# A change to a kernel

A Trainium2 kernel in Tile. Each change is traced through the code before it is run; then its result is given, and at the end why.

## The inputs

From the reference program:

~~~python
D_MODEL = 1024
BATCH = 1
SEQ = 2048
DEPTH = 2
HEAD_DIM = 64
ROT_DIM = HEAD_DIM // 4
ROPE_THETA = 500000.0
BLK = 128
DSW_HEADS = 8
DSW_WIDTH = DSW_HEADS * HEAD_DIM
DSW_PATTERNS = ((128, 1), (512, 4), (2048, 16))
DIFF_HEADS = 4
DIFF_QK_WIDTH = DIFF_HEADS * 2 * HEAD_DIM
DIFF_V_DIM = 2 * HEAD_DIM
DIFF_WIDTH = DIFF_HEADS * DIFF_V_DIM
ATT_SPLITS = (DSW_WIDTH, DSW_WIDTH, DSW_WIDTH, DSW_WIDTH,
              DIFF_QK_WIDTH, DIFF_QK_WIDTH, DIFF_WIDTH, DIFF_WIDTH)
ATT_IN = sum(ATT_SPLITS)
ATT_OUT_IN = DSW_WIDTH + DIFF_WIDTH
SGU_WIDTH = 2 * D_MODEL
SGU_GROUPS = 8
SGU_CHUNK = 128
SGU_IN = 3 * SGU_WIDTH
N_EVEN = (DEPTH + 1) // 2
N_ODD = DEPTH // 2
RMS_EPS = 1e-6
LN_EPS = 1e-5
NEG_INF = -1e30
kernel_name = "hybrid_dilated_diff_sgu_trunk"
_drawn_inputs = setup_inputs
def setup_inputs(seed: int = 0) -> dict:
    key = jax.random.key(seed)
    ks = jax.random.split(key, 20)
    nrm = jax.random.normal
    f32 = jnp.float32
    D = D_MODEL
    return {
        "x": nrm(ks[0], (BATCH, SEQ, D), f32),
        "att_norm": 1.0 + 0.02 * nrm(ks[1], (N_EVEN, D), f32),
        "att_w_in": nrm(ks[2], (N_EVEN, D, ATT_IN), f32) * D ** -0.5,
        "dsw_q_norm": 1.0 + 0.02 * nrm(ks[3], (N_EVEN, HEAD_DIM), f32),
        "dsw_k_norm": 1.0 + 0.02 * nrm(ks[4], (N_EVEN, HEAD_DIM), f32),
        "diff_q_norm": 1.0 + 0.02 * nrm(ks[5], (N_EVEN, HEAD_DIM), f32),
        "diff_k_norm": 1.0 + 0.02 * nrm(ks[6], (N_EVEN, HEAD_DIM), f32),
        "diff_lam_q1": 0.1 * nrm(ks[7], (N_EVEN, HEAD_DIM), f32),
        "diff_lam_k1": 0.1 * nrm(ks[8], (N_EVEN, HEAD_DIM), f32),
        "diff_lam_q2": 0.1 * nrm(ks[9], (N_EVEN, HEAD_DIM), f32),
        "diff_lam_k2": 0.1 * nrm(ks[10], (N_EVEN, HEAD_DIM), f32),
        "diff_subln": 1.0 + 0.02 * nrm(ks[11], (N_EVEN, DIFF_V_DIM), f32),
        "att_w_out": nrm(ks[12], (N_EVEN, ATT_OUT_IN, D), f32) * ATT_OUT_IN ** -0.5,
        "sgu_norm": 1.0 + 0.02 * nrm(ks[13], (N_ODD, D), f32),
        "sgu_w_in": nrm(ks[14], (N_ODD, D, SGU_IN), f32) * D ** -0.5,
        "sgu_ln_g": 1.0 + 0.02 * nrm(ks[15], (N_ODD, SGU_WIDTH), f32),
        "sgu_ln_b": 0.02 * nrm(ks[16], (N_ODD, SGU_WIDTH), f32),
        "sgu_w_s": nrm(ks[17], (N_ODD, SGU_GROUPS, SGU_CHUNK, SGU_CHUNK), f32) * SGU_CHUNK ** -0.5,
        "sgu_b_s": 1.0 + 0.1 * nrm(ks[18], (N_ODD, SGU_GROUPS, SGU_CHUNK), f32),
        "sgu_w_out": nrm(ks[19], (N_ODD, SGU_WIDTH, D), f32) * SGU_WIDTH ** -0.5,
    }
def setup_inputs(seed=0):
    import zlib
    import numpy as np
    out = dict(_drawn_inputs(seed))
    spreads = {}
    factors = {'att_norm': 3.384,
     'dsw_q_norm': 8.0,
     'dsw_k_norm': 8.0,
     'diff_q_norm': 7.192,
     'diff_k_norm': 7.098,
     'diff_lam_q1': 179.712,
     'diff_lam_k1': 34.912,
     'diff_lam_q2': 8.0,
     'diff_lam_k2': 8.0,
     'diff_subln': 7.424,
     'sgu_norm': 4.128,
     'sgu_ln_g': 63.322,
     'sgu_ln_b': 66.206,
     'sgu_b_s': 9.525}
    for name, (base, spread) in spreads.items():
        noise = np.random.default_rng([zlib.crc32(name.encode()), seed]).standard_normal(out[name].shape)
        drawn = base * np.exp(spread * noise) if base else spread * noise
        out[name] = __import__('jax').numpy.asarray(drawn.astype(out[name].dtype))
    for name, factor in factors.items():
        out[name] = (out[name] * factor).astype(out[name].dtype)
    return out
~~~

## The kernel

This version passes the check below. Parts that the changes do not touch are left out, as marked.

~~~python
import math
from contextlib import ExitStack
import concourse.bass as bass
import concourse.tile as tile
from concourse import mybir
from concourse.masks import make_identity
F32 = mybir.dt.float32
F32R = mybir.dt.float32r
I32 = mybir.dt.int32
AF = mybir.ActivationFunctionType
OP = mybir.AluOpType
AX = mybir.AxisListType
PSUM = bass.MemoryType.PSUM
DRAM = bass.MemoryType.DRAM
P = 128
D = 1024
S = 2048
NB = S // P
DC = D // P
HD = 64
ATT_IN = 4096
SW = 2048
SGU_IN = 3 * SW
SG = 8
RMS_EPS = 1e-6
LN_EPS = 1e-5
NEG = -1e30
# ... lines 28 to 33 stand in the diff
    return bass.AP(tensor=ap.tensor, offset=ap.offset, ap=[[0, P], [1, n]])
def _trunk(tc, a, out):
    nc = tc.nc
    V, A, T, G = nc.vector, nc.scalar, nc.tensor, nc.gpsimd
    with ExitStack() as top:
        cst = top.enter_context(tc.tile_pool(name="cst", bufs=1))
        dram = top.enter_context(tc.tile_pool(name="dram", bufs=1, space=DRAM))
        ident = cst.tile([P, P], F32, name="ident")
        make_identity(nc, ident)
        def rsqrt(pool, out_, ss, scale, eps, n):
            v = pool.tile([P, n], F32, name="rs_v", tag=f"rsv{n}", bufs=2)
            t = pool.tile([P, n], F32, name="rs_t", tag=f"rst{n}", bufs=2)
            V.tensor_scalar(v, ss, scale, eps, op0=OP.mult, op1=OP.add)
            V.tensor_scalar(out_.bitcast(I32), v.bitcast(I32), 1, None, op0=OP.logical_shift_right)
            V.tensor_scalar(out_.bitcast(I32), out_.bitcast(I32), -1.0, RSQRT_SEED, op0=OP.mult, op1=OP.add)
            V.tensor_scalar(v, v, -0.5, None, op0=OP.mult)
            for _ in range(3):
                V.tensor_mul(t, out_, out_)
                V.tensor_mul(t, t, v)
                V.scalar_tensor_tensor(out_, t, 1.5, out_, op0=OP.add, op1=OP.mult)
        def split(hi, lo, src, act=True):
            A.copy(hi, src)
            V.tensor_sub(lo, src, hi.bitcast(F32))
        hT_s = [dram.tile([2, P, D], F32, name=f"hT_{b}") for b in range(NB)]
        qk_s = [dram.tile([NB, P, 256], F32, name=f"qk_{c}") for c in range(8)]
# ... lines 59 to 64 stand in the diff
            def b8(name, shape, dt=F32):
                return w1.tile(shape, dt, name=name, tag="b8", bufs=5)
            gx = b8("gx", [P, D])
            nc.sync.dma_start(gx, _row_bcast(a["att_norm"], D))
            base = b8("rope", [P, 2, NB, 16])
            nc.sync.dma_start(base, a["rope"])
            gains = w1.tile([P, 4, 16], F32, name="gains")
            for i, nme in enumerate(("dsw_q_norm", "dsw_k_norm", "diff_q_norm", "diff_k_norm")):
                nc.sync.dma_start(gains[:, i], _row_bcast(a[nme], 16))
            tabs = w1.tile([P, 2, 2, NB, 2, 16], F32, name="tabs")
            for i in range(4):
                k, j = i // 2, i % 2
                gb = gains[:, i, None, :].to_broadcast([P, NB, 16])
                V.tensor_mul(tabs[:, k, 0, :, j], base[:, 0], gb)
                for s in range(2):
                    gs = gains[:, i, None, 8 - 8 * s:16 - 8 * s].to_broadcast([P, NB, 8])
# ... lines 81 to 89 left out
            for nme, (gq, gk) in (("dsw", ("dsw_q_norm", "dsw_k_norm")), ("diff", ("diff_q_norm", "diff_k_norm"))):
                cq = w1.tile([P, 2], F32, name=f"gc_{nme}")
                for hf in range(2):
                    for j, ap in enumerate((a[gq], a[gk])):
                        nc.sync.dma_start(cq[64 * hf:64 * hf + 64, j:j + 1],
                                          bass.AP(tensor=ap.tensor, offset=ap.offset, ap=[[1, 64], [1, 1]]))
                gcl = w1.tile([P, 1], F32, name=f"gcol_{nme}")
# ... lines 97 to 99 left out
                gcol.append(gcl)
# ... lines 101 to 114 left out
            def prep(b):
                xt = b8("xt", [P, D])
                nc.sync.dma_start(xt, a["x"][b * P:(b + 1) * P])
                ss = w1.tile([P, 1], F32, name="ss", tag="ss", bufs=2)
                sq = b8("sqx", [P, D])
                A.activation(sq, xt, AF.Square, accum_out=ss)
                rs = w1.tile([P, 1], F32, name="rs", tag="rs", bufs=2)
                rsqrt(w1, rs, ss, 1.0 / D, RMS_EPS, 1)
                V.scalar_tensor_tensor(xt, xt, rs, gx, op0=OP.mult, op1=OP.mult)
                hT = w1.tile([P, 2, DC, P], F32R, name="hT", tag="hT", bufs=HT_BUFS)
                for q in range(2):
                    pt = ps.tile([P, 4, P], F32, name="ptx", tag="ptq", bufs=1)
                    for i in range(4):
                        T.transpose(pt[:, i], xt[:, (4 * q + i) * P:(4 * q + i + 1) * P], ident)
                    split(hT[:, 0, 4 * q:4 * q + 4], hT[:, 1, 4 * q:4 * q + 4], pt)
                G.dma_start(hT_s[b].rearrange("s p e -> p s e"), hT.rearrange("p s c t -> p s (c t)").bitcast(F32))
                return hT
            def load_w(c):
                got = []
                for dc in range(DC):
                    raw = w1.tile([P, 512], F32, name="wr", tag="wr", bufs=2)
                    nc.sync.dma_start(raw, a["att_w_in"][c, P * dc:P * dc + P])
                    hi = w1.tile([P, 512], F32R, name="wh", tag="wh", bufs=W_BUFS)
                    lo = w1.tile([P, 512], F32R, name="wl", tag="wl", bufs=W_BUFS)
                    split(hi, lo, raw)
                    got.append((hi, lo))
                return got
            def norm_rope(raw, c, b):
                r4 = raw.rearrange("p b (g d) -> p (b g) d", d=HD)
                sq = w1.tile([P, 8, HD], F32, name="sqk", tag="sqk", bufs=1)
                A.activation(sq, r4, AF.Square)
                ss = w1.tile([P, 8], F32, name="ss8", tag="ss8", bufs=2)
                V.tensor_reduce(ss, sq, axis=AX.X, op=OP.add)
                rs = w1.tile([P, 8], F32, name="rs8", tag="rs8", bufs=2)
                rsqrt(w1, rs, ss, 1.0 / HD, RMS_EPS, 8)
                V.tensor_mul(r4, r4, rs[:, :, None].to_broadcast([P, 8, HD]))
                t1 = w1.tile([P, 2, 2, 2, 16], F32, name="t1", tag="t1", bufs=1)
                t2 = w1.tile([P, 2, 2, 2, 16], F32, name="t2", tag="t2", bufs=1)
                for i in range(2):
                    rot = raw[:, i].rearrange("p (k h d) -> p k h d", k=2, h=2)[:, :, :, 0:16]
                    ta, tb = (tabs[:, c // 4, j, b + i, :, None, :] for j in range(2))
                    V.tensor_mul(t1[:, i], rot, ta.to_broadcast([P, 2, 2, 16]))
                    for s in range(2):
                        V.tensor_mul(t2[:, i, :, :, 8 * s:8 * s + 8], rot[:, :, :, 8 - 8 * s:16 - 8 * s],
                                     tb[:, :, :, 8 * s:8 * s + 8].to_broadcast([P, 2, 2, 8]))
                V.tensor_add(r4[:, :, 0:16], t1.rearrange("p b k h d -> p (b k h) d"),
# ... lines 161 to 171 stand in the diff
                    pm = ps.tile([P, 512], F32, name="pm", tag="pm", bufs=2)
                    for dc in range(DC):
                        T.matmul(pm, hT[:, 0, dc], w[dc][0], start=dc == 0, stop=False)
                        T.matmul(pm, hT[:, 0, dc], w[dc][1], start=False, stop=False)
                        T.matmul(pm, hT[:, 1, dc], w[dc][0], start=False, stop=dc == DC - 1)
                    if b % 2 == 0:
                        raw = w1.tile([P, 2, 256], F32, name="raw", tag="raw", bufs=2)
                        vg = w1.tile([P, 2, 2, P], F32, name="vg", tag="vg", bufs=2)
                    A.copy(raw[:, b % 2], pm[:, 0:256])
                    A.copy(vg[:, b % 2, 0], pm[:, 256:384])
                    gt = vg[:, b % 2, 1]
                    A.activation(gt, pm[:, 384:512], AF.Tanh, scale=0.5)
                    V.scalar_tensor_tensor(gt, gt, 1.0, pm[:, 384:512], op0=OP.add, op1=OP.mult)
                    yield
                    if b % 2:
                        G.dma_start(vg_s[c][P * (b - 1):P * (b + 1)].rearrange("(b p) e -> p b e", p=P),
                                    vg.rearrange("p b k e -> p b (k e)"))
                        norm_rope(raw, c, b - 1)
            def build(c, i):
                gc = gcol[c // 4]
                qs = w1.tile([P, S], F32R, name="qs", tag="qs", bufs=2)
                kh = w1.tile([P, S], F32R, name="kh", tag="kh", bufs=2)
                kl = w1.tile([P, S], F32R, name="kl", tag="kl", bufs=2)
                for hf in range(2):
                    for isk in (1, 0):
                        rows = w1.tile([P, 8, 2, HD], F32, name="rows", tag="rows", bufs=2)
                        for d in range(2):
                            nc.sync.dma_start(rows[:, :, d], qk_s[c][8 * hf:8 * hf + 8, :, P * isk + HD * i:P * isk + HD * i + HD]
                                              .rearrange("b p e -> p b e"))
                        for q in range(2):
                            sl = slice(1024 * hf + 512 * q, 1024 * hf + 512 * q + 512)
                            pt = ps.tile([P, 512], F32, name="ptq", tag="ptq", bufs=1)
                            for j in range(4):
                                T.transpose(pt[:, P * j:P * j + P],
                                            rows[:, 4 * q + j].rearrange("p d e -> p (d e)"), ident)
                            if isk:
                                ko = [z[:, sl].rearrange("p (b r n) -> p b n r", b=4, r=4) for z in (kh, kl)]
                                split(ko[0], ko[1], pt.rearrange("p (b n r) -> p b n r", b=4, r=4))
                            else:
                                A.activation(qs[:, sl], pt, AF.Copy, scale=gc)
                                V.scalar_tensor_tensor(qs[64:, sl], pt[64:], gc[64:], qs[64:, sl].bitcast(F32),
                                                       op0=OP.mult, op1=OP.subtract)
                return qs, kh, kl
            def operands(unit, pat, n):
# ... lines 216 to 219 left out
                if pat == 1:
                    bb, r = n // 4, n % 4
                    lo = max(4 * bb - 4, 0)
                    rk = [z.rearrange("p (b r n) -> p r b n", b=NB, r=4)[:, r, lo:4 * bb + 4] for z in (kh, kl)]
                    return qs[:, 512 * bb + r:512 * bb + 512:4], rk, P if bb == 0 else 2 * P
                rk = [z.rearrange("p (b r n u) -> p r u b n", b=NB, r=4, u=4)[:, n % 4, n // 4] for z in (kh, kl)]
                return qs[:, n::16], rk, P
            def dsw_head(c, i, unit, vt):
# ... lines 228 to 231 left out
                for pat in (1, 0, 2):
                    for t0 in range(0, NB, 4):
                        um = u3[:, t0:t0 + 4] if pat == 2 else w1.tile([P, 4, 66], F32, name="um", tag="um", bufs=2)
                        pu = ps.tile([P, 4, 65], F32, name="pu", tag="pu", bufs=1)
                        for g0 in range(t0, t0 + 4, 2):
# ... lines 237 to 266 left out
                            for t in range(2):
                                nk = ws[t] // P
                                for k in range(nk):
                                    vb = g0 + t - (1, 4, 0)[pat] * (nk - 1 - k)
                                    T.matmul(pu[:, g0 - t0 + t], pTs[:, t, P * k:P * k + P],
                                             vt[pat][:, vb, 65 * i:65 * i + 65], start=k == 0, stop=k == nk - 1)
                        A.copy(um[:, :, 0:65], pu)
                        yield
                        if pat == 0:
                            G.dma_start(u_s[0][h][P * t0:P * t0 + 512].rearrange("(b p) e -> p b e", p=P), um)
                        elif pat == 1:
                            G.dma_start(u_s[1][h][P * t0:P * t0 + 512].rearrange("(p r) e -> p r e", r=4), um)
                u12 = b8("u12", [P, 2, NB, 66])
                for p in range(2):
                    nc.sync.dma_start(u12[:, p], u_s[p][h].rearrange("(p r) e -> p r e", r=NB))
                us = [u12[:, 0], u12[:, 1], u3]
                lc, vc = (0, slice(1, 65)) if i == 0 else (64, slice(0, 64))
                dm = w1.tile([P, 3, NB], F32, name="dm", tag="dm", bufs=2)
                mx = w1.tile([P, NB], F32, name="mx", tag="mx", bufs=2)
                lw = w1.tile([P, 3, NB], F32, name="lw", tag="lw", bufs=2)
                V.tensor_tensor(mx, us[0][:, :, 65], us[1][:, :, 65], op=OP.min)
                V.tensor_tensor(mx, mx, us[2][:, :, 65], op=OP.min)
                for p in range(3):
                    V.tensor_sub(dm[:, p], mx, us[p][:, :, 65])
                A.activation(dm, dm, AF.Exp)
                for p in range(3):
                    V.tensor_mul(lw[:, p], dm[:, p], us[p][:, :, lc])
                V.tensor_add(lw[:, 0], lw[:, 0], lw[:, 1])
                V.tensor_add(lw[:, 0], lw[:, 0], lw[:, 2])
                V.reciprocal(lw[:, 1], lw[:, 0])
                for p in range(3):
                    V.scalar_tensor_tensor(dm[:, p], dm[:, p], 0.5, lw[:, 1], op0=OP.mult, op1=OP.mult)
                    V.tensor_mul(us[p][:, :, vc], us[p][:, :, vc], dm[:, p, :, None].to_broadcast([P, NB, HD]))
                    if p:
                        V.tensor_add(us[0][:, :, vc], us[0][:, :, vc], us[p][:, :, vc])
                o = us[0][:, :, vc]
# ... lines 303 to 309 stand in the diff
                    nc.sync.dma_start(v[32 * r:32 * r + 32], z[r])
            def dsw_unit(c):
                vt = {}
                for pat in (1, 0, 2):
                    v = b8("vt", [P, NB, 130])
                    G.memset(v[:, :, 0::129], 1.0)
                    if pat == 0:
                        load_v(v[:, :, 1:129], c)
                    elif pat == 1:
# ... lines 319 to 321 left out
                    else:
                        nc.sync.dma_start(v[:, :, 1:129], vg_s[c][:, 0:P].rearrange("(q r) e -> q r e", r=NB))
                    vt[pat] = v
                for i in range(2):
                    u = build(c, i)
                    yield
                    yield from dsw_head(c, i, u, vt)
            def diff_unit(c):
                units = []
                for i in range(2):
                    units.append(build(c, i))
                    yield
                v = b8("vd", [P, NB, P])
                load_v(v, c)
                for i in range(NB):
                    if i % 4 == 0:
                        od = w1.tile([P, 4, P], F32, name="od", tag="od", bufs=2)
                        ss = w1.tile([P, 4], F32, name="ssd", tag="ssd", bufs=2)
                    L = P * (i + 1)
                    pr, ll = [], []
                    for qs, kh, kl in units:
# ... lines 343 to 346 left out
                        for k in range(nch):
# ... lines 348 to 350 left out
                            T.matmul(s_ps[:, :w], lq, kh[:, 512 * k:512 * k + w], start=True, stop=False)
                            T.matmul(s_ps[:, :w], lq, kl[:, 512 * k:512 * k + w], start=False, stop=True)
                            msk = md[:, 512 - w:] if k == nch - 1 else md[:, 0:1].to_broadcast([P, w])
                            V.tensor_tensor_reduce(sm[:, 512 * k:512 * k + w], s_ps[:, :w], msk, -0.125,
                                                   1e38 if k == 0 else nm[:, k - 1:k], OP.add, OP.min,
                                                   nm[:, k:k + 1])
                        A.activation(sm[:, :L], sm[:, :L], AF.Exp, bias=nm[:, nch - 1:nch], scale=-1.0,
                                     accum_out=lsum)
                        pr.append(sm)
                        ll.append(lsum)
                    cf = w1.tile([P, 1], F32, name="cf", tag="cf", bufs=2)
                    V.reciprocal(cf, ll[1])
                    V.tensor_scalar(cf, cf, ll[0], neglam, op0=OP.mult, op1=OP.mult)
                    V.scalar_tensor_tensor(pr[0][:, :L], pr[1][:, :L], cf, pr[0][:, :L], op0=OP.mult, op1=OP.add)
                    r0 = w1.tile([P, 1], F32, name="r0", tag="r0", bufs=2)
                    V.reciprocal(r0, ll[0])
                    po = ps.tile([P, P], F32, name="po", tag="pu", bufs=1)
                    for k4 in range(0, i + 1, 4):
                        n = min(4, i + 1 - k4)
                        pT = ps.tile([P, 4, P], F32, name="pTd", tag="pT", bufs=2)
                        for k in range(n):
                            T.transpose(pT[:, k], pr[0][:, P * (k4 + k):P * (k4 + k) + P], ident)
                        pTs = w1.tile([P, 4, P], F32, name="pTds", tag="pTs", bufs=3)
                        A.copy(pTs[:, :n], pT[:, :n])
                        for k in range(n):
                            T.matmul(po, pTs[:, k], v[:, k4 + k], start=k4 + k == 0, stop=k4 + k == i)
                    yield i + 1
                    V.tensor_scalar(od[:, i % 4], po, r0, None, op0=OP.mult)
                    sq = w1.tile([P, P], F32, name="sqd", tag="sqk", bufs=1)
                    A.activation(sq, od[:, i % 4], AF.Square, accum_out=ss[:, i % 4:i % 4 + 1])
                    if i % 4 == 3:
                        rs = w1.tile([P, 4], F32, name="rsd", tag="rsd", bufs=2)
                        rsqrt(w1, rs, ss, 1.0 / P, RMS_EPS, 4)
                        gt = w1.tile([P, 4, P], F32, name="gtd", tag="gtd", bufs=2)
                        rows = slice(P * (i - 3), P * (i + 1))
                        nc.sync.dma_start(gt, vg_s[c][rows, P:2 * P].rearrange("(b p) e -> p b e", p=P))
# ... lines 387 to 472 stand in the diff
                for q in range(0, kc, n):
                    raw = w1.tile([P, n, w], F32, name="wr", tag="wr", bufs=2)
                    nc.sync.dma_start(raw, src[:, q:q + n, c0:c0 + w])
                    hi = w1.tile([P, n, w], F32R, name="wh", tag="wh", bufs=6)
                    lo = w1.tile([P, n, w], F32R, name="wl", tag="wl", bufs=6)
# ... lines 478 to 539 stand in the diff
                        th = w1.tile([P, 512], F32, name="th", tag="ge", bufs=2)
# ... lines 541 to 552 stand in the diff
                        for n in range(2):
# ... lines 554 to 562 stand in the diff
def _host_constants():
    import numpy as np
    f = np.float32
    pos = np.arange(S, dtype=f)
    inv = f(1) / (f(500000.0) ** (np.arange(0, 16, 2, dtype=f) / f(16)))
    ang = pos[:, None] * inv[None]
    c, s = np.cos(ang), np.sin(ang)
    rope = np.stack([np.concatenate([c, c], 1), np.concatenate([-s, s], 1)], 0)
    rope = np.ascontiguousarray(rope.reshape(2, NB, P, 16).transpose(2, 0, 1, 3)).astype(f)
    q = np.arange(P)
# ... lines 573 to 578 left out
    return {"rope": rope, "mask1": band(pi1), "mask2": band(col),
            "tri": (q[:, None] <= q[None, :]).astype(f)}
def _unit_columns(w):
    return w.reshape(D, 2, 4, 4, P).transpose(1, 3, 0, 2, 4).reshape(8, D, 512)
def kernel(**inputs):
    import numpy as np
    import concourse.bacc as bacc
    from concourse.bass_utils import run_bass_kernel_spmd
    z = {k: np.asarray(v) for k, v in inputs.items()}
    arr = {
        "x": z["x"][0], "att_norm": z["att_norm"], "att_w_in": _unit_columns(z["att_w_in"][0]),
        "att_w_out": z["att_w_out"][0], "sgu_norm": z["sgu_norm"], "sgu_w_in": z["sgu_w_in"][0],
        "sgu_ln_g": z["sgu_ln_g"], "sgu_ln_b": z["sgu_ln_b"], "sgu_w_out": z["sgu_w_out"][0],
        "w_sT": z["sgu_w_s"][0].transpose(2, 0, 1), "b_sT": z["sgu_b_s"][0].T,
# ... lines 593 to 608 left out
~~~

## The check

Each version is built for the chip and then run in the instruction-level simulator with its race detector on. The run must end, and the outputs must be finite and agree with the reference within bounds. A version can fail by a data race, a semaphore race, a deadlock, NaN or inf, wrong values, a read of memory that it has not written, or a refusal by the build. The simulator fills memory that was never written with NaN and refuses most reads of bytes that still belong to an earlier tile. Tile gives a tile its slot at its first write; tiles of one tag take their slots in the order in which the code first writes them, while other ready work may be reordered; a deadlock over slots is found when the kernel is built.

## Change 1, to the kernel above

~~~diff
--- before.py
+++ after.py
@@ -28,6 +28,8 @@
 LAM_INIT = 0.8 - 0.6 * math.exp(-0.3 * 0)
 UNITS = (4, 0, 5, 1, 6, 2, 7, 3)
 HT_BUFS = 2
+LEAD = 4
+VS_BUFS = 2
 W_BUFS = 9
 RSQRT_SEED = float(0x5F3759DF)
 def _row_bcast(ap, n):
@@ -59,6 +61,9 @@
         vg_s = [dram.tile([S, 256], F32, name=f"vg_{c}") for c in range(8)]
         u_s = [[dram.tile([S, 66], F32, name=f"u{p}_{h}") for h in range(8)] for p in range(2)]
         y_s = dram.tile([S, D], F32, name="y_s")
+        yT_s = [dram.tile([2, P, D], F32, name=f"yT_{b}") for b in range(NB)]
+        x1p_s = [dram.tile([P, D], F32, name=f"x1p_{b}") for b in range(NB)]
+        ycol = {c: P * n for n, c in enumerate(UNITS)}
         with ExitStack() as st:
             w1 = st.enter_context(tc.tile_pool(name="A_w", bufs=1))
             ps = st.enter_context(tc.tile_pool(name="A_ps", bufs=1, space=PSUM))
@@ -161,11 +166,13 @@
                              t2.rearrange("p b k h d -> p (b k h) d"))
                 G.dma_start(qk_s[c][b:b + 2].rearrange("b p e -> p b e"), raw)
             def project(c):
+                first = c == UNITS[0]
+                nxt = prep(0) if first else None
                 w = load_w(c)
                 raw = None
                 for b in range(NB):
-                    if c == UNITS[0]:
-                        hT = prep(b)
+                    if first:
+                        hT, nxt = nxt, prep(b + 1) if b + 1 < NB else None
                     else:
                         hT = w1.tile([P, 2, DC, P], F32R, name="hT", tag="hT", bufs=HT_BUFS)
                         nc.sync.dma_start(hT.rearrange("p s c t -> p s (c t)").bitcast(F32), hT_s[b].rearrange("s p e -> p s e"))
@@ -303,7 +310,7 @@
                 gt = w1.tile([P, NB, HD], F32, name="gt", tag="gt", bufs=1)
                 nc.sync.dma_start(gt, vg_s[c][:, P + HD * i:P + HD * i + HD].rearrange("(p r) e -> p r e", r=NB))
                 V.tensor_mul(gt, gt, o)
-                G.dma_start(y_s[:, P * c + HD * i:P * c + HD * i + HD].rearrange("(p r) e -> p r e", r=NB), gt)
+                G.dma_start(y_s[:, ycol[c] + HD * i:ycol[c] + HD * i + HD].rearrange("(p r) e -> p r e", r=NB), gt)
             def load_v(v, c):
                 z = vg_s[c][:, 0:P].rearrange("(b n r) e -> r n b e", n=32, r=4)
                 for r in range(4):
@@ -387,86 +394,67 @@
                         V.tensor_mul(gt, gt, sg[:, None, :].to_broadcast([P, 4, P]))
                         V.tensor_mul(od, od, rs[:, :, None].to_broadcast([P, 4, P]))
                         V.tensor_mul(od, od, gt)
-                        G.dma_start(y_s[rows, P * c:P * c + P].rearrange("(b p) e -> p b e", p=P), od)
-            for _ in project(UNITS[0]):
-                pass
+                        G.dma_start(y_s[rows, ycol[c]:ycol[c] + P].rearrange("(b p) e -> p b e", p=P), od)
+            def out_partial():
+                for n in range(2):
+                    es = slice(512 * n, 512 * n + 512)
+                    w = []
+                    for c in UNITS[:7]:
+                        raw = w1.tile([P, 512], F32, name="wr", tag="wr", bufs=2)
+                        nc.sync.dma_start(raw, a["att_w_out"][P * c:P * c + P, es])
+                        hi = w1.tile([P, 512], F32R, name="wh", tag="wh", bufs=W_BUFS)
+                        lo = w1.tile([P, 512], F32R, name="wl", tag="wl", bufs=W_BUFS)
+                        split(hi, lo, raw)
+                        w.append((hi, lo))
+                    for b in range(NB):
+                        yT = w1.tile([P, 2, DC, P], F32R, name="yT", tag="hT", bufs=HT_BUFS)
+                        if n == 0:
+                            yt = w1.tile([P, 7, P], F32, name="yt", tag="rows", bufs=2)
+                            nc.sync.dma_start(yt.rearrange("p c e -> p (c e)"), y_s[P * b:P * b + P, 0:7 * P])
+                            for q, k in ((0, 4), (4, 3)):
+                                pt = ps.tile([P, 4, P], F32, name="pty", tag="ptq", bufs=1)
+                                for i in range(k):
+                                    T.transpose(pt[:, i], yt[:, q + i], ident)
+                                split(yT[:, 0, q:q + k], yT[:, 1, q:q + k], pt[:, :k])
+                            G.dma_start(yT_s[b].rearrange("s p e -> p s e")[:, :, 0:7 * P],
+                                        yT.rearrange("p s c t -> p s (c t)")[:, :, 0:7 * P].bitcast(F32))
+                        else:
+                            nc.sync.dma_start(yT.rearrange("p s c t -> p s (c t)")[:, :, 0:7 * P].bitcast(F32),
+                                              yT_s[b].rearrange("s p e -> p s e")[:, :, 0:7 * P])
+                        xr = w1.tile([P, 512], F32, name="xr", tag="raw", bufs=2)
+                        nc.sync.dma_start(xr, a["x"][P * b:P * b + P, es])
+                        pm = ps.tile([P, 512], F32, name="pmo", tag="pm", bufs=2)
+                        for i in range(7):
+                            T.matmul(pm, yT[:, 0, i], w[i][0], start=i == 0, stop=False)
+                            T.matmul(pm, yT[:, 0, i], w[i][1], start=False, stop=False)
+                            T.matmul(pm, yT[:, 1, i], w[i][0], start=False, stop=i == 6)
+                        V.tensor_add(xr, pm, xr)
+                        G.dma_start(x1p_s[b][:, es], xr)
+                        yield
+            def filler():
+                for c in UNITS:
+                    yield from project(c)
+                yield from out_partial()
+            fill, done = filler(), 0
+            def fill_to(n):
+                nonlocal done
+                while done < n:
+                    next(fill, None)
+                    done += 1
             for n, c in enumerate(UNITS):
-                fill = project(UNITS[n + 1]) if n + 1 < 8 else iter(())
-                total, done, step = (28.0, 0.0, 0) if c < 4 else (8.0 + 136.0, 0.0, 0)
+                total, part, last = (30.0 if c < 4 else 144.0), 0.0, n == 7
+                fill_to(16 * (n + 1) + (0 if last else LEAD))
                 for wgt in (dsw_unit(c) if c < 4 else diff_unit(c)):
-                    done += wgt or (1.0 if c < 4 else 4.0)
-                    while step < min(16, 17 * done / total):
-                        next(fill, None)
-                        step += 1
-                for _ in fill:
-                    pass
+                    part += wgt or (1.0 if c < 4 else 4.0)
+                    goal = 16 * (n + 1) + (32 if last else 16) * part / total
+                    fill_to(goal if last else min(goal + LEAD, 128))
+            fill_to(200)
         x1_s = [dram.tile([P, D], F32, name=f"x1_{b}") for b in range(NB)]
-        with ExitStack() as st:
-            w1 = st.enter_context(tc.tile_pool(name="C_w", bufs=1))
-            ps = st.enter_context(tc.tile_pool(name="C_ps", bufs=1, space=PSUM))
-            wo = [[w1.tile([P, 512], F32R, name=f"wo{k}_{c}") for c in range(16)] for k in range(2)]
-            for c in range(8):
-                raw = w1.tile([P, 2, 512], F32, name="wr", tag="wr", bufs=4)
-                nc.sync.dma_start(raw, a["att_w_out"][P * c:P * c + P].rearrange("p (n e) -> p n e", n=2))
-                for n in range(2):
-                    split(wo[0][2 * c + n], wo[1][2 * c + n], raw[:, n])
-            for b in range(NB):
-                yt = w1.tile([P, D], F32, name="yt", tag="yt", bufs=3)
-                nc.sync.dma_start(yt, y_s[b * P:(b + 1) * P])
-                xt = w1.tile([P, D], F32, name="xt", tag="xt", bufs=3)
-                nc.sync.dma_start(xt, a["x"][b * P:(b + 1) * P])
-                hi = w1.tile([P, DC, P], F32R, name="yTh", tag="yTh", bufs=3)
-                lo = w1.tile([P, DC, P], F32R, name="yTl", tag="yTl", bufs=3)
-                for q in range(2):
-                    pt = ps.tile([P, 4, P], F32, name="pty", tag="pty", bufs=2)
-                    for i in range(4):
-                        T.transpose(pt[:, i], yt[:, (4 * q + i) * P:(4 * q + i + 1) * P], ident)
-                    split(hi[:, 4 * q:4 * q + 4], lo[:, 4 * q:4 * q + 4], pt)
-                for n in range(2):
-                    pm = ps.tile([P, 512], F32, name="pmo", tag="pmo", bufs=4)
-                    for dc in range(DC):
-                        T.matmul(pm, hi[:, dc], wo[0][2 * dc + n], start=dc == 0, stop=False)
-                        T.matmul(pm, hi[:, dc], wo[1][2 * dc + n], start=False, stop=False)
-                        T.matmul(pm, lo[:, dc], wo[0][2 * dc + n], start=False, stop=dc == DC - 1)
-                    V.tensor_add(xt[:, 512 * n:512 * n + 512], pm, xt[:, 512 * n:512 * n + 512])
-                G.dma_start(x1_s[b], xt)
+        h2_s = [dram.tile([2, P, D], F32, name=f"h2_{b}") for b in range(NB)]
         with ExitStack() as st:
             w1 = st.enter_context(tc.tile_pool(name="D_w", bufs=1))
             ps = st.enter_context(tc.tile_pool(name="D_ps", bufs=1, space=PSUM))
             NG, GB = 4, 4
-            gx = w1.tile([P, D], F32, name="gx2")
-            nc.sync.dma_start(gx, _row_bcast(a["sgu_norm"], D))
-            lng = w1.tile([P, SW], F32, name="lng")
-            nc.sync.dma_start(lng, _row_bcast(a["sgu_ln_g"], SW))
-            lnb = w1.tile([P, SW], F32, name="lnb")
-            nc.sync.dma_start(lnb, _row_bcast(a["sgu_ln_b"], SW))
-            bs = w1.tile([P, SG], F32, name="bs")
-            nc.sync.dma_start(bs, a["b_sT"])
-            wsh = w1.tile([P, SG, P], F32R, name="wsh")
-            wsl = w1.tile([P, SG, P], F32R, name="wsl")
-            tri = w1.tile([P, P], F32, name="tri")
-            nc.sync.dma_start(tri, a["tri"])
-            wsr = w1.tile([P, SG, P], F32, name="wsr", tag="wr", bufs=2)
-            nc.sync.dma_start(wsr, a["w_sT"])
-            V.tensor_mul(wsr, wsr, tri[:, None, :].to_broadcast([P, SG, P]))
-            split(wsh, wsl, wsr)
-            def prep2(b):
-                xt = w1.tile([P, D], F32, name="x1t", tag="x1t", bufs=2)
-                nc.sync.dma_start(xt, x1_s[b])
-                sq = w1.tile([P, D], F32, name="sq1", tag="sq", bufs=1)
-                ss = w1.tile([P, 1], F32, name="ss", tag="ss", bufs=2)
-                A.activation(sq, xt, AF.Square, accum_out=ss)
-                rs = w1.tile([P, 1], F32, name="rs", tag="rs", bufs=2)
-                rsqrt(w1, rs, ss, 1.0 / D, RMS_EPS, 1)
-                V.scalar_tensor_tensor(sq, xt, rs, gx, op0=OP.mult, op1=OP.mult)
-                hi = w1.tile([P, DC, P], F32R, name="hTh", tag="hTh", bufs=GB)
-                lo = w1.tile([P, DC, P], F32R, name="hTl", tag="hTl", bufs=GB)
-                for q in range(2):
-                    pt = ps.tile([P, 4, P], F32, name="ptx", tag="ptx", bufs=1)
-                    for i in range(4):
-                        T.transpose(pt[:, i], sq[:, (4 * q + i) * P:(4 * q + i + 1) * P], ident)
-                    split(hi[:, 4 * q:4 * q + 4], lo[:, 4 * q:4 * q + 4], pt)
-                return hi, lo
             def load_w(src, kc, c0, w):
                 got = []
                 n = 1024 // w
@@ -478,62 +466,114 @@
                     split(hi, lo, raw)
                     got += [(hi[:, k], lo[:, k]) for k in range(n)]
                 return got
+            gx = w1.tile([P, D], F32, name="gx2")
+            nc.sync.dma_start(gx, _row_bcast(a["sgu_norm"], D))
+            wo = w1.tile([P, 2, D], F32R, name="wo")
+            lastw = w1.tile([P, D], F32, name="wr", tag="wr", bufs=2)
+            nc.sync.dma_start(lastw, a["att_w_out"][P * UNITS[7]:P * UNITS[7] + P])
+            split(wo[:, 0], wo[:, 1], lastw)
+            def finish(b):
+                yt = w1.tile([P, P], F32, name="yt", tag="yt", bufs=2)
+                nc.sync.dma_start(yt, y_s[P * b:P * b + P, 7 * P:8 * P])
+                xt = w1.tile([P, D], F32, name="x1t", tag="x1t", bufs=1)
+                nc.sync.dma_start(xt, x1p_s[b])
+                pt = ps.tile([P, 4, P], F32, name="pty", tag="ptx", bufs=1)
+                T.transpose(pt[:, 0], yt, ident)
+                yT = w1.tile([P, 2, P], F32R, name="yT", tag="yT", bufs=2)
+                split(yT[:, 0], yT[:, 1], pt[:, 0])
+                for n in range(2):
+                    es = slice(512 * n, 512 * n + 512)
+                    po = ps.tile([P, 512], F32, name="pof", tag="po", bufs=2)
+                    T.matmul(po, yT[:, 0], wo[:, 0, es], start=True, stop=False)
+                    T.matmul(po, yT[:, 0], wo[:, 1, es], start=False, stop=False)
+                    T.matmul(po, yT[:, 1], wo[:, 0, es], start=False, stop=True)
+                    V.tensor_add(xt[:, es], po, xt[:, es])
+                G.dma_start(x1_s[b], xt)
+                sq = w1.tile([P, D], F32, name="sq1", tag="sq", bufs=1)
+                ss = w1.tile([P, 1], F32, name="ss", tag="ss", bufs=2)
+                A.activation(sq, xt, AF.Square, accum_out=ss)
+                rs = w1.tile([P, 1], F32, name="rs", tag="rs", bufs=2)
+                rsqrt(w1, rs, ss, 1.0 / D, RMS_EPS, 1)
+                V.scalar_tensor_tensor(sq, xt, rs, gx, op0=OP.mult, op1=OP.mult)
+                hT = w1.tile([P, 2, DC, P], F32R, name="h2T", tag="h2T", bufs=1)
+                for q in range(2):
+                    pt = ps.tile([P, 4, P], F32, name="ptx", tag="ptx", bufs=1)
+                    for i in range(4):
+                        T.transpose(pt[:, i], sq[:, (4 * q + i) * P:(4 * q + i + 1) * P], ident)
+                    split(hT[:, 0, 4 * q:4 * q + 4], hT[:, 1, 4 * q:4 * q + 4], pt)
+                G.dma_start(h2_s[b].rearrange("s p e -> p s e"), hT.rearrange("p s c t -> p s (c t)").bitcast(F32))
             win = a["sgu_w_in"].rearrange("(c p) e -> p c e", p=P)
             wout = a["sgu_w_out"].rearrange("(c p) e -> p c e", p=P)
-            def proj(pm, h, w):
+            for b in range(GB):
+                finish(b)
+            bs = w1.tile([P, SG], F32, name="bs")
+            nc.sync.dma_start(bs, a["b_sT"])
+            wsp = w1.tile([P, 2, SG, P], F32R, name="wsp")
+            tri = w1.tile([P, P], F32, name="tri", tag="yt", bufs=2)
+            nc.sync.dma_start(tri, a["tri"])
+            wsr = w1.tile([P, SG, P], F32, name="wsr", tag="wr", bufs=2)
+            nc.sync.dma_start(wsr, a["w_sT"])
+            V.tensor_mul(wsr, wsr, tri[:, None, :].to_broadcast([P, SG, P]))
+            split(wsp[:, 0], wsp[:, 1], wsr)
+            def proj(pm, hT, w):
                 for dc in range(DC):
-                    T.matmul(pm, h[0][:, dc], w[dc][0], start=dc == 0, stop=False)
-                    T.matmul(pm, h[0][:, dc], w[dc][1], start=False, stop=False)
-                    T.matmul(pm, h[1][:, dc], w[dc][0], start=False, stop=dc == DC - 1)
+                    T.matmul(pm, hT[:, 0, dc], w[dc][0], start=dc == 0, stop=False)
+                    T.matmul(pm, hT[:, 0, dc], w[dc][1], start=False, stop=False)
+                    T.matmul(pm, hT[:, 1, dc], w[dc][0], start=False, stop=dc == DC - 1)
             for gi in range(NG):
                 blocks = range(GB * gi, GB * gi + GB)
+                ahead = iter(range(GB * (gi + 1), min(GB * (gi + 2), NB)))
                 hT, vv, st6, acc = {}, {}, {}, {}
                 for c in range(4):
                     w = load_w(win, DC, SW + 512 * c, 512)
                     for b in blocks:
                         if c == 0:
-                            hT[b] = prep2(b)
+                            hT[b] = w1.tile([P, 2, DC, P], F32R, name="hT", tag="hT", bufs=GB)
+                            nc.sync.dma_start(hT[b].rearrange("p s c t -> p s (c t)").bitcast(F32),
+                                              h2_s[b].rearrange("s p e -> p s e"))
                             vv[b] = w1.tile([P, SW], F32, name="vv", tag="vv", bufs=GB)
                             st6[b] = w1.tile([P, 4, 6], F32, name="st6", tag="st6", bufs=GB + 1)
                         pm = ps.tile([P, 512], F32, name="pm", tag="pm", bufs=3)
                         proj(pm, hT[b], w)
                         A.activation(vv[b][:, 512 * c:512 * c + 512], pm, AF.Gelu)
                         V.bn_stats(st6[b][:, c], vv[b][:, 512 * c:512 * c + 512])
-                        if c == 3:
-                            mv = w1.tile([P, 2], F32, name="mv", tag="mv", bufs=2)
-                            V.bn_aggr(mv, st6[b])
-                            rs = w1.tile([P, 1], F32, name="rs", tag="rs", bufs=2)
-                            rsqrt(w1, rs, mv[:, 1:2], 1.0, LN_EPS, 1)
-                            nmu = w1.tile([P, 1], F32, name="nmu", tag="nmu", bufs=2)
-                            V.tensor_scalar(nmu, mv[:, 0:1], -1.0, None, op0=OP.mult)
-                            for q in range(4):
-                                sl = slice(512 * q, 512 * q + 512)
-                                vn = w1.tile([P, 512], F32, name="vn", tag="vn", bufs=2)
-                                V.scalar_tensor_tensor(vn, vv[b][:, sl], nmu, lng[:, sl], op0=OP.add, op1=OP.mult)
-                                V.scalar_tensor_tensor(vn, vn, rs, lnb[:, sl], op0=OP.mult, op1=OP.add)
-                                vh = w1.tile([P, 512], F32R, name="vh", tag="vh", bufs=2)
-                                vl = w1.tile([P, 512], F32R, name="vl", tag="vl", bufs=2)
-                                split(vh, vl, vn)
-                                pp = ps.tile([P, 512], F32, name="pp", tag="pp", bufs=2)
-                                for k in range(2):
-                                    g = 2 * q + k
-                                    cs = slice(256 * k, 256 * k + 256)
-                                    T.matmul(pp[:, cs], wsh[:, g], vh[:, cs], start=True, stop=False)
-                                    T.matmul(pp[:, cs], wsh[:, g], vl[:, cs], start=False, stop=False)
-                                    T.matmul(pp[:, cs], wsl[:, g], vh[:, cs], start=False, stop=True)
-                                    A.activation(vv[b][:, 256 * g:256 * g + 256], pp[:, cs], AF.Identity,
-                                                 bias=bs[:, g:g + 1])
+                rstd, nmu = {}, {}
+                for b in blocks:
+                    mv = w1.tile([P, 2], F32, name="mv", tag="mv", bufs=2)
+                    V.bn_aggr(mv, st6[b])
+                    rstd[b] = w1.tile([P, 1], F32, name="rstd", tag="rstd", bufs=GB)
+                    rsqrt(w1, rstd[b], mv[:, 1:2], 1.0, LN_EPS, 1)
+                    nmu[b] = w1.tile([P, 1], F32, name="nmu", tag="nmu", bufs=GB)
+                    V.tensor_scalar(nmu[b], mv[:, 0:1], -1.0, None, op0=OP.mult)
                 for c in range(4):
                     sl = slice(512 * c, 512 * c + 512)
-                    w = load_w(win, DC, 512 * c, 512)
+                    ln = w1.tile([P, 2, 512], F32, name="ln", tag="ln", bufs=1)
+                    for k, nme in enumerate(("sgu_ln_g", "sgu_ln_b")):
+                        src = a[nme]
+                        nc.sync.dma_start(ln[:, k], bass.AP(tensor=src.tensor, offset=src.offset + 512 * c,
+                                                            ap=[[0, P], [1, 512]]))
+                    wu = load_w(win, DC, 512 * c, 512)
                     for b in blocks:
+                        vn = w1.tile([P, 512], F32, name="vn", tag="vn", bufs=2)
+                        V.scalar_tensor_tensor(vn, vv[b][:, sl], nmu[b], ln[:, 0], op0=OP.add, op1=OP.mult)
+                        V.scalar_tensor_tensor(vn, vn, rstd[b], ln[:, 1], op0=OP.mult, op1=OP.add)
+                        vs = w1.tile([P, 2, 512], F32R, name="vs", tag="vs", bufs=VS_BUFS)
+                        split(vs[:, 0], vs[:, 1], vn)
+                        pp = ps.tile([P, 512], F32, name="pp", tag="pp", bufs=2)
+                        for k in range(2):
+                            g = 2 * c + k
+                            cs = slice(256 * k, 256 * k + 256)
+                            T.matmul(pp[:, cs], wsp[:, 0, g], vs[:, 0, cs], start=True, stop=False)
+                            T.matmul(pp[:, cs], wsp[:, 0, g], vs[:, 1, cs], start=False, stop=False)
+                            T.matmul(pp[:, cs], wsp[:, 1, g], vs[:, 0, cs], start=False, stop=True)
+                            A.activation(vv[b][:, 256 * g:256 * g + 256], pp[:, cs], AF.Identity,
+                                         bias=bs[:, g:g + 1])
                         pm = ps.tile([P, 512], F32, name="pm", tag="pm", bufs=3)
-                        proj(pm, hT[b], w)
+                        proj(pm, hT[b], wu)
                         ge = w1.tile([P, 512], F32, name="ge", tag="ge", bufs=2)
                         A.activation(ge, pm, AF.Gelu)
                         V.scalar_tensor_tensor(vv[b][:, sl], ge, 0.5, vv[b][:, sl], op0=OP.mult, op1=OP.mult)
                     w = load_w(win, DC, 2 * SW + 512 * c, 512)
-                    wo2 = load_w(wout[:, 4 * c:4 * c + 4], 4, 0, 1024)
                     for b in blocks:
                         pm = ps.tile([P, 512], F32, name="pm", tag="pm", bufs=3)
                         proj(pm, hT[b], w)
@@ -541,12 +581,16 @@
                         A.activation(th, pm, AF.Tanh, scale=0.5)
                         V.scalar_tensor_tensor(th, th, 1.0, pm, op0=OP.add, op1=OP.mult)
                         V.tensor_mul(vv[b][:, sl], vv[b][:, sl], th)
+                    wo2 = load_w(wout[:, 4 * c:4 * c + 4], 4, 0, 1024)
+                    for nb in ahead:
+                        finish(nb)
+                        break
+                    for b in blocks:
                         pt = ps.tile([P, 4, P], F32, name="pty", tag="ptx", bufs=1)
                         for i in range(4):
                             T.transpose(pt[:, i], vv[b][:, 512 * c + P * i:512 * c + P * i + P], ident)
-                        yh = w1.tile([P, 4, P], F32R, name="yh", tag="yh", bufs=2)
-                        yl = w1.tile([P, 4, P], F32R, name="yl", tag="yl", bufs=2)
-                        split(yh, yl, pt)
+                        yT = w1.tile([P, 2, 4, P], F32R, name="yT2", tag="yT2", bufs=2)
+                        split(yT[:, 0], yT[:, 1], pt)
                         if c == 0:
                             acc[b] = w1.tile([P, D], F32, name="acc", tag="acc", bufs=GB)
                             nc.sync.dma_start(acc[b], x1_s[b])
@@ -554,9 +598,9 @@
                             es = slice(512 * n, 512 * n + 512)
                             po = ps.tile([P, 512], F32, name="po", tag="po", bufs=2)
                             for i in range(4):
-                                T.matmul(po, yh[:, i], wo2[i][0][:, es], start=i == 0, stop=False)
-                                T.matmul(po, yh[:, i], wo2[i][1][:, es], start=False, stop=False)
-                                T.matmul(po, yl[:, i], wo2[i][0][:, es], start=False, stop=i == 3)
+                                T.matmul(po, yT[:, 0, i], wo2[i][0][:, es], start=i == 0, stop=False)
+                                T.matmul(po, yT[:, 0, i], wo2[i][1][:, es], start=False, stop=False)
+                                T.matmul(po, yT[:, 1, i], wo2[i][0][:, es], start=False, stop=i == 3)
                             V.tensor_add(acc[b][:, es], po, acc[b][:, es])
                         if c == 3:
                             G.dma_start(out[b * P:(b + 1) * P], acc[b])
~~~

### Trace

1. The diff, in order.
 - Constants: `LEAD = 4` and `VS_BUFS = 2`.
 - DRAM: `yT_s` and `x1p_s`; `ycol` maps each unit to a column of `y_s`.
 - `project`: prep is called one block ahead on tag `hT`, two slots.
 - `dsw_head` and `diff_unit`: stores into `y_s` move to `ycol[c]`.
 - `out_partial`: new, using tags `wr`, `wh`, `wl`, `hT`, `rows`, `raw` and PSUM `ptq`, `pm`.
 - `filler`, `fill_to` and the driver loop replace the full drain of `project`.
 - Pool C is removed. Pool D gains `finish`, `wo`, `wsp` and `h2_s`; the layer norm moves into the `c` loop.

2. `project`, the look-ahead. The line `hT, nxt = nxt, prep(b + 1) if b + 1 < NB else None` parses as a pair whose second member is conditional. At b=0, hT(0) is held and prep(1) takes slot 1. At b=1, prep(2) needs slot 0, whose readers are the matmuls of b=0 and the store to `hT_s[0]`, all issued earlier. At b=15, `nxt` is None. Two slots suffice. In the next unit hT(0) is reloaded from `hT_s[0]`, which prep(0) wrote.

3. `ycol`. UNITS is (4, 0, 5, 1, 6, 2, 7, 3), so unit 4 has column 0 and unit 3 has column 896. `out_partial` pairs column block n with `a["att_w_out"][P * c:P * c + P, es]` for `UNITS[:7]` in the same order, and `finish` pairs `y_s[..., 7 * P:8 * P]` with `UNITS[7]`. The contraction is only permuted and split 7+1, so the indexing agrees.

4. The driver: does each unit's data exist before that unit reads it? The old loop ran `for _ in fill: pass`, which exhausted the generator. The new one counts `next` calls. In `project` the order within a block is: the copies into `raw` and `vg`, then `yield`, then `if b % 2:` with the store to `vg_s[c]` and `norm_rope(raw, c, b - 1)`, which stores to `qk_s[c][b:b + 2]`. The stores of a pair therefore come after the odd block's yield and need one more `next`.

5. First trip: n=0, c=4. `fill_to(16 * 1 + 4)` makes 20 calls. The 16th stops at the yield of b=15; the 17th resumes, stores blocks 14 and 15 and goes on to unit 0's first block. So `diff_unit(4)` finds everything written. Middle trip: n=3 makes it 68, and call 65 resumes past the yield of that unit's b=15. The lead covers the tail here.

6. Last trip: n=6 limits itself with `min(goal + LEAD, 128)`, so `done` is at most 128 after it. n=7 has `last` true, so `fill_to(16 * 8 + 0)` brings it to exactly 128. Eight units yield 16 times each, so call 128 stops at the yield of b=15 in `project(3)`. The store to `vg_s[3][1792:2048]` and `norm_rope(raw, 3, 14)` have not been issued.

7. Does something in `dsw_unit(3)` resume the generator before the reads? Its first `yield` comes after `u = build(c, i)`. Before that, pattern 0 calls `load_v`, which reads `vg_s[c][:, 0:P]` over all 2048 rows; pattern 2 reads `vg_s[c][:, 0:P]` again over all rows. `build(3, 0)` at hf=1 reads `qk_s[c][8:16]`, blocks 14 and 15 among them. Only when control returns to the driver does `fill_to(goal)` make call 129. The lines left out for pattern 1 are not needed for this.

8. Can dependency tracking put those stores before the reads anyway? Tile orders accesses as the code traces them. For rows 1792 to 2047 of `vg_s[3]` and blocks 14 and 15 of `qk_s[3]` the read is traced first, so the later store is ordered after the read. Nothing earlier writes those bytes: each `vg_s` and `qk_s` tile has its own name and is stored only once per pair, in `project`. The read meets never-written DRAM on every schedule. It is not a race, since the pair is ordered, in the wrong direction. The values go on through transposes and scores of unit 3 as NaN if the read itself is not refused.

9. `out_partial`. It starts at call 129, after unit 7 (n=6) has been traced, so columns 0 to 895 of `y_s` are written. `yt` takes 3584 bytes in a `rows` slot of 4096. Only chunks 0 to 6 of `yT` are written, and only 0 to 6 are stored or multiplied. Seven weight pairs fit in nine buffers. For n=1 it reads `yT_s[b]` up to 896, written at n=0. Its 32 yields follow the store to `x1p_s`, and `fill_to(200)` exhausts it.

10. Could a slot cycle be found at build first? `raw` and `vg` are held across yields with two slots each, and their releases come when call 129 is traced, before `xr` first takes a `raw` slot in `out_partial`. The unit side uses `qs`, `kh` and `kl` only within its own order, and no `rows` tile is held across a yield. No cycle appears.

11. Pool D. PSUM: `ptx` 1, `po` 2, `pm` 3, `pp` 2, in all eight banks. SBUF per partition in KiB: wo 8, gx 4, wr 8, wh and wl 48, yt 1, x1t 4, sq 4, h2T 8, yT 2, wsp 8, hT 32, vv 32, ln 4, vn 4, vs 8, ge 4, yT2 8, acc 16: 203 KiB, or 207872 bytes. `ident` adds 512 and the small tiles about 1088, giving 209472. The Trainium skill gives about 208 KiB usable, 212992 bytes, so it fits.

12. `finish` order. Blocks 0 to 3 run before the loop; `ahead` yields one block per `c`, four per group, so `h2_s` and `x1_s` of group gi+1 are stored before they are loaded. In `pp` the two groups use disjoint columns and each finishes before the other starts. The Trainium skill says a first matmul clears only the written-bits, not the data, so the earlier half stays intact.

13. Weighing: steps 2, 3 and 9 to 12 close. Steps 6 to 8 show a certain fault at the last unit: with `LEAD` dropped to 0 and a cap of 128, the final pair's stores come after the reads. The build should accept it. The first failure forecast is the read of unwritten DRAM in unit 3, with NaN as its alternative symptom.

Verdict before the run: it reads memory that it has not written, or goes out of bounds (chance of passing: 4 in 100).

### Result

The version produced NaN or inf.

~~~text
NonfiniteError: vg_3_92 has 32768 nan elements, 50%
~~~

## Trying a fix

Steps 6 to 8 found this: call 128 leaves unit 3's last stores untraced. `vg_3_92` is `vg_s[3]`; its missing rows 1792 to 2047 across 128 value columns are the 32768 NaN elements. The 50% implies a 65536-element access, likely pattern 1's left-out load of 512 rows.

~~~diff
--- before.py
+++ after.py
@@ -444,5 +444,5 @@
             for n, c in enumerate(UNITS):
                 total, part, last = (30.0 if c < 4 else 144.0), 0.0, n == 7
-                fill_to(16 * (n + 1) + (0 if last else LEAD))
+                fill_to(16 * (n + 1) + (1 if last else LEAD))
                 for wgt in (dsw_unit(c) if c < 4 else diff_unit(c)):
                     part += wgt or (1.0 if c < 4 else 4.0)
~~~

Call 129 now resumes `project(3)` after block 15 and traces both stores before `dsw_unit(3)` reads. The same call traces block 0 of `out_partial`, whose seven `y_s` column blocks are already stored; the earlier cap of 128 stays. Seven weight pairs fit nine slots, and nothing new remains held across its yield. No tile is added. The remaining risk is a fault in pool D or in left-out lines hidden by the early stop. Chance of passing: 90 in 100.

The patched version passed the check.

The pass confirms that call 129, made before `dsw_unit(3)` is traced, cures the fault; the patched version was not run on a chip. "nothing new remains held across its yield" is false: that call leaves the `wh` and `wl` pairs held for later blocks. Pattern 1 was a guess at left-out lines. One block of `out_partial` is now traced before unit 3 instead of between its parts. The `yield` still stands before the stores, so a driver counting exactly 16 calls per unit would fail again.

## Why change 1 failed

The deciding rule is Tile's: it orders accesses as they are traced, so a store traced after a read of the same bytes cannot supply that read. Before the change, `for _ in project(UNITS[0]):` ran the first `project`, and `for _ in fill:` each later one, past its last `yield`, whatever the count. A chip would read whatever the DRAM held, so it would be harmed too (not run).

The trace in hindsight. The forecast named the right fault. Its verdict was a read of unwritten memory; the run reported that read as NaN, which step 13 gave as the alternative symptom. Steps 6 to 8 decided it and hold. Step 7 set aside the left-out pattern 1 lines, yet the message likely comes from them; its conclusion did not rest on them. The patched version, which keeps everything else, settles the doubts of steps 2, 3 and 9 to 12 for the simulator only.

To carry over. When a generator that feeds a consumer is paced by counting its yields, check which stores stand after the last yield counted, and whether the final consumer still gets the extra call that earlier ones received from a lead.
